# A change to a kernel

A Trainium2 kernel in raw Bass. Each change is traced through the code before it is run; then its result is given, and at the end why.

## The inputs

From the reference program:

~~~python
D_MODEL = 1024
BATCH = 1
SEQ = 512
DEPTH = 1
HEAD_DIM = 64
ATTN_WIDTH = D_MODEL // 2
ATTN_HEADS = ATTN_WIDTH // HEAD_DIM
MOBA_BLOCK = 256
MOBA_TOPK = 3
Q_CHUNK = 64
POOL_WIDTH = D_MODEL // 4
POOL_WINDOWS = (2, 4, 8, 16)
POOL_GROUPS = len(POOL_WINDOWS)
POOL_GROUP_DIM = POOL_WIDTH // POOL_GROUPS
CONV_WIDTH = D_MODEL // 4
CONV_KERNEL = 31
N_BRANCHES = 3
D_FF = -(-8 * D_MODEL // (3 * 256)) * 256
REL_BUCKETS = 32
REL_MAX_DIST = 128
EPS = 1e-6
NEG = -1e30
IN_WIDTH = 3 * ATTN_WIDTH + POOL_WIDTH + 2 * CONV_WIDTH + N_BRANCHES * D_MODEL
IN_SPLITS = [ATTN_WIDTH, 2 * ATTN_WIDTH, 3 * ATTN_WIDTH,
             3 * ATTN_WIDTH + POOL_WIDTH,
             3 * ATTN_WIDTH + POOL_WIDTH + 2 * CONV_WIDTH]
kernel_name = "hybrid_gated_moba_pool_conv_block"
_drawn_inputs = setup_inputs
def setup_inputs(seed: int = 0) -> dict:
    key = jax.random.key(seed)
    ks = jax.random.split(key, 20)
    def nrm(k, shape, s):
        return jax.random.normal(k, shape, jnp.float32) * s
    gd = POOL_GROUP_DIM
    return {
        "x": nrm(ks[0], (BATCH, SEQ, D_MODEL), 1.0),
        "pre_mix_g": 1.0 + nrm(ks[1], (DEPTH, D_MODEL), 0.1),
        "w_in": nrm(ks[2], (DEPTH, D_MODEL, IN_WIDTH), D_MODEL ** -0.5),
        "b_gate": nrm(ks[3], (DEPTH, N_BRANCHES * D_MODEL), 0.1),
        "w_attn_o": nrm(ks[4], (DEPTH, ATTN_WIDTH, D_MODEL), ATTN_WIDTH ** -0.5),
        "rel_bias": nrm(ks[5], (REL_BUCKETS, ATTN_HEADS), 0.5),
        "w_pool_g": nrm(ks[6], (DEPTH, POOL_GROUPS, gd, gd), gd ** -0.5),
        "pool_scale": 1.0 + nrm(ks[7], (DEPTH, POOL_WIDTH), 0.1),
        "w_pool_o": nrm(ks[8], (DEPTH, POOL_WIDTH, D_MODEL), POOL_WIDTH ** -0.5),
        "w_dw": nrm(ks[9], (DEPTH, CONV_KERNEL, CONV_WIDTH), CONV_KERNEL ** -0.5),
        "b_dw": nrm(ks[10], (DEPTH, CONV_WIDTH), 0.02),
        "conv_ln_g": 1.0 + nrm(ks[11], (DEPTH, CONV_WIDTH), 0.1),
        "conv_ln_b": nrm(ks[12], (DEPTH, CONV_WIDTH), 0.02),
        "w_conv_o": nrm(ks[13], (DEPTH, CONV_WIDTH, D_MODEL), CONV_WIDTH ** -0.5),
        "w_out": nrm(ks[14], (DEPTH, D_MODEL, D_MODEL), D_MODEL ** -0.5),
        "post_mix_g": 1.0 + nrm(ks[15], (DEPTH, D_MODEL), 0.1),
        "pre_ffn_g": 1.0 + nrm(ks[16], (DEPTH, D_MODEL), 0.1),
        "w_ffn_in": nrm(ks[17], (DEPTH, D_MODEL, 2 * D_FF), D_MODEL ** -0.5),
        "w_ffn_out": nrm(ks[18], (DEPTH, D_FF, D_MODEL), D_FF ** -0.5),
        "post_ffn_g": 1.0 + nrm(ks[19], (DEPTH, D_MODEL), 0.1),
    }
def setup_inputs(seed=0):
    import zlib
    import numpy as np
    out = dict(_drawn_inputs(seed))
    spreads = {}
    factors = {'b_dw': 2.787, 'conv_ln_b': 6.365}
    for name, (base, spread) in spreads.items():
        noise = np.random.default_rng([zlib.crc32(name.encode()), seed]).standard_normal(out[name].shape)
        drawn = base * np.exp(spread * noise) if base else spread * noise
        out[name] = __import__('jax').numpy.asarray(drawn.astype(out[name].dtype))
    for name, factor in factors.items():
        out[name] = (out[name] * factor).astype(out[name].dtype)
    return out
~~~

## The kernel

This version passes the check below. Parts that the changes do not touch are left out, as marked.

~~~python
import math
from contextlib import ExitStack
import numpy as np
import concourse.bass as bass
from concourse import mybir
F32 = mybir.dt.float32
F32R = mybir.dt.float32r
BF16 = mybir.dt.bfloat16
ALU = mybir.AluOpType
ACT = mybir.ActivationFunctionType
P = 128
SEQ = 512
D_MODEL = 1024
DFF = 2816
TOK = SEQ // P
KT = D_MODEL // P
PAIRS = 4
# ... lines 18 to 23 stand in the diff
CONV_K = 31
CONV_PAD = 32
POOL_PAD = 16
EPS = 1e-6
BIAS_LEN = 640
MASKED = -1e30
FIRST_UNITS = 6
V_UNITS = 4
# ... lines 32 to 41 left out
RING = 3
TOK_HALF = SEQ // 2
K_HALF = KT // 2
# ... lines 45 to 68 left out
C11_MADE, C21_PART, C21_MADE, C22_MADE = 26, 28, 30, 35
def sum_count(which, k, count):
    return which * PIECES + (k + count - 1) // 2 + 1
def down_slot(n):
# ... lines 73 to 80 stand in the diff
def pair_size(p):
    return 2 + PAIR_GATES[p]
def pair_first(p):
    return FIRST_UNITS + V_UNITS + sum(pair_size(m) for m in range(p))
# ... lines 85 to 94 stand in the diff
    base = 16512
    def at(name, kb, shape, dtype=F32):
        return nc.alloc_sbuf_tensor_at(name, [P] + shape, dtype, offset=base + int(kb * 1024))
    raw = at("raw", 0, [RING, 1024])
    w_hi = at("w_hi", 12, [RING, 1024], F32R)
    w_lo = at("w_lo", 24, [RING, 1024], F32R)
    h_hi = at("h_hi", 36, [KT, SEQ], F32R)
    h_lo = at("h_lo", 52, [KT, SEQ], F32R)
# ... lines 103 to 106 left out
    bias_vec = at("bias_vec", 72, [BIAS_LEN])
    junk_x = at("junk_x", 76, [D_MODEL + 8], BF16)
    conv_gate = at("conv_gate", 96, [2, SEQ])
    u_pool = at("u_pool", 190, [2, POOL_PAD + SEQ])
    sum_a = at("sum_a", 194.25, [2, POOL_PAD + SEQ])
    sum_b = at("sum_b", 118, [2, POOL_PAD + SEQ])
# ... lines 113 to 119 stand in the diff
    v_store = at("v_store", 100, [PAIRS, TOK, P])
    o_sum = at("o_sum", 156, [SEQ])
    v_parts = at("v_parts", 158, [2, TOK, P], F32R)
    pT_hi = at("pT_hi", 162, [TOK, SEQ], F32R)
    pT_lo = at("pT_lo", 170, [TOK, SEQ], F32R)
# ... lines 125 to 163 left out
    ident = at("ident", 202, [P])
# ... lines 165 to 168 left out
    vec = at("vec", 206, [V_LEN])
    const = at("const", 206.5, [C_LEN])
    half_bias = at("half_bias", 206.75, [GATES])
    half_dw = at("half_dw", 207, [2 * CONV_K])
# ... lines 173 to 175 left out
    stat = at("stat", 207.34375, [96])
    spare = at("spare", 207.75, [8])
    with ExitStack() as ctx:
        bank = [ctx.enter_context(nc.psum_tensor(f"bank{i}", [P, SEQ], F32)) for i in range(8)]
        def sem(name):
            return ctx.enter_context(nc.semaphore(name))
        raw_full = [sem(f"raw_full{i}") for i in range(RING)]
        x_full = [sem(f"x_full{i}") for i in range(TOK)]
        x1_full = [sem("x1_full0"), sem("x1_full1")]
        gain_full, vec_full, tab_full, pool_w_full = (
            sem("gain_full"), sem("vec_full"), sem("tab_full"), sem("pool_w_full"))
        bias_stored, bias_full, out_stored = sem("bias_stored"), sem("bias_full"), sem("out_stored")
        hi_done, lo_done, unit_done = sem("hi_done"), sem("lo_done"), sem("unit_done")
# ... lines 189 to 196 stand in the diff
        s_full, s_read, exp_done, inv_done, p_ready = (
            sem("s_full"), sem("s_read"), sem("exp_done"), sem("inv_done"), sem("p_ready"))
        t_full, t_hi, t_read = sem("t_full"), sem("t_hi"), sem("t_read")
        vo_full, vo_hi, vo_read = sem("vo_full"), sem("vo_hi"), sem("vo_read")
        v_full, v_kept = sem("v_full"), sem("v_kept")
        o_moved, o_summed = sem("o_moved"), sem("o_summed")
        conv_step, ln_act, ln_dve, ln_mm, ln_rstd, d_done, br_split, br_mm, br_act, br_ready = (
            sem("conv_step"), sem("ln_act"), sem("ln_dve"), sem("ln_mm"), sem("ln_rstd"), sem("d_done"),
            sem("br_split"), sem("br_mm"), sem("br_act"), sem("br_ready"))
        sums_done, sums_scaled = sem("sums_done"), sem("sums_scaled")
        mix_read, mix_part, mix_sum, m_hi, m_lo = sem("mix_read"), sem("mix_part"), sem("mix_sum"), sem("m_hi"), sem("m_lo")
        d0_full, d1_full, yg_done, x1_done, h2_hi, h2_lo, xt2_done = (
            sem("d0_full"), sem("d1_full"), sem("yg_done"), sem("x1_done"), sem("h2_hi"), sem("h2_lo"),
# ... lines 210 to 212 left out
        pair_full = [sem("pair_full0"), sem("pair_full1")]
        w_summed, last_summed, blk_hi_done, blk_lo_done, prod_done = (
            sem("w_summed"), sem("last_summed"), sem("blk_hi_done"), sem("blk_lo_done"), sem("prod_done"))
        part_moved, u22_done, g_sum_done = sem("part_moved"), sem("u22_done"), sem("g_sum_done")
        u4_full, y1_full, c_gained, y_gained, out_ready = (
            sem("u4_full"), sem("y1_full"), sem("c_gained"), sem("y_gained"), sem("out_ready"))
        c22_gained = sem("c22_gained")
        comb_step = [sem("comb_step0"), sem("comb_step1")]
        f_summed, s_hi_done, s_lo_done, p_moved, c_made = (
            sem("f_summed"), sem("s_hi_done"), sem("s_lo_done"), sem("p_moved"), sem("c_made"))
        block = ctx.enter_context(nc.Block())
        x_tiles = x[0].rearrange("(t p) d -> p t d", p=P)
        w_dn_k = w_ffn_out[0].rearrange("(k p) n -> p k n", p=P)
# ... lines 226 to 262 stand in the diff
                        r0, c = (g % 2) * 64, g // 2
                        sp.dma_start(pool_w[r0:r0 + 64, c, r0:r0 + 64], w_pool_g[0, g]).then_inc(pool_w_full, 16)
            for n in range(V_UNITS):
                u = FIRST_UNITS + n
                load(u, u % RING, w_in[COL_V // P + n], whole)
            def pair_loads(p):
                for j in range(pair_size(p)):
                    tile = [COL_Q, COL_K][j] // P + p if j < 2 else COL_GATE // P + first_gate(p) + (j - 2)
                    u = pair_first(p) + j
                    load(u, u % RING, w_in[tile], whole)
                    if j == 4:
                        if p:
# ... lines 275 to 280 stand in the diff
            for m in range(KT):
                u = U_MIX + m
                load(u, u % RING, w_branch[m], whole)
                if m == 3:
                    sp.wait_ge(vo_read, 12)
                    sp.dma_start(x1[:, 0:2, :], x_tiles[:, 0:2, :]).then_inc(x1_full[0], 16)
            for n in range(8):
                u = U_OUT + n
                half, kp = n // 4, n % 4
                load(u, u % RING, w_out[half, kp], whole)
                if n == 7:
                    sp.wait_ge(m_lo, KT)
                    sp.dma_start(gain[:, :], bass.AP(post_mix_g.tensor, 0, [[0, P], [1, D_MODEL]])).then_inc(gain_full, 16)
# ... lines 294 to 340 left out
            for m, t in enumerate((2, 3, 0, 1)):
                for half in range(2):
                    sp.wait_ge(out_ready, 2 * m + half + 1)
                    sp.dma_start(out[0, t * P:(t + 1) * P, half * SEQ:(half + 1) * SEQ],
                                 x1[:, t, half * SEQ:(half + 1) * SEQ]).then_inc(out_stored, 16)
            sp.wait_ge(out_stored, 16 * 2 * TOK)
        @block.gpsimd
        def _(pool):
            pool.memset(ident[:, :], 0.0).then_inc(pool_tick, 1)
            pool.wait_ge(pool_tick, 1)
            pool.affine_select(out=ident[:, :], in_=ident[:, :], compare_op=ALU.not_equal, fill=1.0, base=0,
                               pattern=[[-1, P]], channel_multiplier=1).then_inc(ident_done, 1)
            tick = 1
            pool.memset(bias_vec[0:8, 0:P - 1], 8 * MASKED).then_inc(bias_filled, 1)
            pool.memset(bias_vec[0:8, P - 1:], 8.0).then_inc(bias_filled, 1)
# ... lines 356 to 370 stand in the diff
                span = slice(P - 1 + near, P - 1 + far)
                pool.tensor_scalar(bias_vec[0:8, span], bias_vec[0:8, span], table[0:8, bucket:bucket + 1], None, ALU.mult)\
                    .then_inc(bias_spread, 1)
            n = POOL_PAD + SEQ
            def link(ins):
                nonlocal tick
                ins.then_inc(pool_tick, 1)
                tick += 1
# ... lines 379 to 385 stand in the diff
            pool.tensor_tensor(sum_b[64:P, 1, 15:n], sum_a[64:P, 1, 15:n], sum_a[64:P, 1, 7:n - 8], ALU.add)\
                .then_inc(sums_done, 1)
            comb_count = [0, 0]
            def comb_dma(to, src, rows, chain, add=False):
# ... lines 390 to 392 left out
                if add:
                    pool.dma_start(comb[to, rows, :], src, accum_op=ALU.add).then_inc(comb_step[chain], 16)
# ... lines 395 to 474 left out
        def _(act):
            def hi(u, slot):
                act.wait_ge(raw_full[slot], _raw_count(u, slot))
                if not (isinstance(u, int) and u < RING):
                    act.wait_ge(unit_done, in_ring(u) - RING + 1 if isinstance(u, int) else u)
                act.activation(w_hi[:, ring_slot(u, slot), :], raw[:, slot, :], ACT.Copy).then_inc(hi_done, 1)
            def ring_slot(u, slot):
                return in_ring(u) % RING
            def hi_at(u, slot, hslot, loads, done):
                act.wait_ge(raw_full[slot], loads)
                act.wait_ge(unit_done, done)
                act.activation(w_hi[:, hslot, :], raw[:, slot, :], ACT.Copy).then_inc(hi_done, 1)
            nsq = 0
            over_model = 1.0 / math.sqrt(D_MODEL)
            def square_sum(in_, col, scrap, scale=1.0):
                nonlocal nsq
                if nsq:
# ... lines 492 to 519 stand in the diff
                if t < TOK - 1:
# ... lines 521 to 528 stand in the diff
                act.wait_ge(s_read, 8 * p + i + 1)
                if i >= 2:
                    act.wait_ge(t_full, 8 * p + i - 1)
                act.activation(prob[:, i % 2, 0:w], neg_logit[:, i % 2, 0:w], ACT.Exp, bias=neg_max[:, i:i + 1],
                               scale=-1.0, accum_out=row_sum[:, i:i + 1]).then_inc(exp_done, 1)
            def pT_hi_part(p, i):
# ... lines 535 to 538 left out
                act.activation(pT_hi[:, 0:qt + 1, qt * P:(qt + 1) * P],
                               bank[5 + i % 2][:, 0:(qt + 1) * P].rearrange("p (k c) -> p k c", c=P),
                               ACT.Copy).then_inc(t_hi, 1)
# ... lines 542 to 611 left out
            def branch_steps(j):
# ... lines 613 to 621 left out
                if j == 7:
                    act.wait_ge(ln_dve, 7)
                    for c in range(2):
                        act.activation(conv_acc[:, c, :], conv_acc[:, c, :], ACT.Identity,
                                       scale=vec[:, V_LNG + c:V_LNG + c + 1],
# ... lines 627 to 631 left out
                if j == 8:
                    for c in range(2):
                        act.wait_ge(br_mm, c + 1)
                        act.activation(br_hi[:, 4 + c, :], bank[5 + c][:, :], ACT.Copy,
                                       scale=vec[:, V_PSCALE + c:V_PSCALE + c + 1]).then_inc(br_act, 1)
# ... lines 637 to 643 left out
            def wo_hi_part(n):
                u = U_OUT + n
                half, kp = divmod(n, 4)
# ... lines 647 to 849 left out
        def _(dve):
            def lo(dst, slot, src_hi, count):
                dve.wait_ge(hi_done, count)
                dve.tensor_tensor(dst, src_hi[0], src_hi[1], ALU.subtract).then_inc(lo_done, 1)
            def lo_at(slot, hslot, count):
                lo(w_lo[:, hslot, :], slot, (raw[:, slot, :], w_hi[:, hslot, :].bitcast(F32)), count)
            def lo_int(u):
                lo_at(u % RING, in_ring(u) % RING, u + 1)
            def wo_lo_part(n):
                u = U_OUT + n
                half, kp = divmod(n, 4)
                ks = slice(2 * kp, 2 * kp + 2)
                lo(wo_lo[half][:, ks, :], u % RING, (k2(raw[:, u % RING, :]), wo_hi[half][:, ks, :].bitcast(F32)), u + 1)
            dve.memset(x_tok[:, :, D_MODEL:D_MODEL + 1], math.sqrt(D_MODEL * EPS)).then_inc(eps_put, 1)
            dve.memset(pool_w[:, :, :], 0.0).then_inc(prep_done, 1)
# ... lines 865 to 906 stand in the diff
                for tap in (first, first + 1):
                    for c in range(2):
                        dve.wait_ge(conv_step, 2 * tap + (2 + c - 1))
                        dve.scalar_tensor_tensor(out=conv_acc[:, c, :], in0=u_conv[:, c, tap + 2:tap + 2 + SEQ],
                                                 scalar=half_dw[:, tap + c * CONV_K:tap + c * CONV_K + 1],
                                                 in1=conv_acc[:, c, :], op0=ALU.mult, op1=ALU.add).then_inc(conv_step, 1)
# ... lines 913 to 1001 left out
            def pair_steps(p):
                for j in range(pair_size(p)):
# ... lines 1004 to 1014 left out
                    if j < 2:
                        dve.wait_ge(qk_hi, 2 * p + j + 1)
                        for head, rows in enumerate(HEAD_ROWS):
                            if j == 0:
                                dst, part = q_parts[HEAD_ROWS[1 - head], head, :], q_parts[rows, head, :]
                            else:
                                dst, part = k_lo2[rows, head, :], k_hi2[rows, head, :]
# ... lines 1022 to 1178 left out
            def blocks_lo(n, group, q):
# ... lines 1180 to 1182 left out
                elif group == 1:
                    dst, src, part = blk_lo[:, 1:3, :], w_sum[:, :, :], blk_hi[:, 1:3, :]
                elif group == 2:
                    dst, src, part = blk_lo[:, 3:5, :], raw_pair[:, :, q, 0:SEQ], blk_hi[:, 3:5, :]
                else:
                    dst, src, part = g3_lo[:, :, :], raw_pair[:, :, q, SEQ:], g3_hi[:, :, :]
# ... lines 1189 to 1248 left out
            def s_lo_part(n):
                done = down_split_count(n - 1)
                for m, (ph, k, i, count) in enumerate(down_loads(n)):
                    ks = slice(k, k + count)
                    dve.wait_ge(s_hi_done, done + m + 1)
                    to, part = s_lo[:, n % RING, i:i + count, :], s_hi[:, n % RING, i:i + count, :].bitcast(F32)
# ... lines 1255 to 1294 left out
            def add_x1(c, i, t, half):
                cols, r = slice(half * SEQ, (half + 1) * SEQ), 60 + (t + 2) % TOK
# ... lines 1297 to 1341 left out
        def _(pe):
            def mm3(dst, a_hi, a_lo, b_hi, b_lo, start, stop, resumed=False):
                pe.matmul(dst, a_hi, b_hi, start=start, stop=False, skip_group_check=resumed)
                pe.matmul(dst, a_hi, b_lo, start=False, stop=False, skip_group_check=resumed)
                return pe.matmul(dst, a_lo, b_hi, start=False, stop=stop, skip_group_check=resumed)
            def unit(slot, dst, m_hi_, m_lo_, before_k=None, cols=slice(0, SEQ)):
                for k in range(KT):
                    if before_k:
                        before_k(k)
                    ins = mm3(dst[:, cols], w_hi[:, slot, k * P:(k + 1) * P], w_lo[:, slot, k * P:(k + 1) * P],
# ... lines 1352 to 1398 stand in the diff
                q = slice(qt * P, qt * P + P)
                if i >= 2:
                    pe.wait_ge(s_read, 8 * p + i - 1)
# ... lines 1402 to 1413 left out
            def attend(p, head):
                pe.wait_ge(t_read, 8 * p + 4 * head + 4)
                pe.wait_ge(vo_read, 3 * p + 1 + head)
                for kb in range(TOK):
                    q = slice(kb * P, SEQ)
                    pe.matmul(bank[7][:, q], v_parts[:, head, kb, :], pT_hi[:, kb, q], start=kb == 0, stop=False)
                    ins = pe.matmul(bank[7][:, q], v_parts[:, head, kb, :], pT_lo[:, kb, q], start=False,
                                    stop=kb == TOK - 1)
                ins.then_inc(vo_full, 1)
            def v_unit(n):
                u = FIRST_UNITS + n
# ... lines 1425 to 1433 stand in the diff
                ins.then_inc(unit_done, 1)
            for n in range(V_UNITS):
                v_unit(n)
            def attention_step(p, j):
                last = p == PAIRS - 1
                if last and j == 0:
                    pe.wait_ge(ln_dve, 1)
                    pe.wait_ge(t_read, 8 * p)
                    for n, part in enumerate((t1, t2)):
                        for c in range(2):
                            ins = pe.matmul(bank[5][:, :], mean_w[:, :], part[:, c, :], start=(n + c == 0),
                                            stop=(n + c == 2))
                    ins.then_inc(ln_mm, 1)
                if last and j == 2:
                    pe.wait_ge(ln_dve, 3)
                    for n, part in enumerate((t1, t2)):
                        for c in range(2):
                            ins = pe.matmul(bank[6][:, :], mean_w[:, :], part[:, c, :], start=(n + c == 0),
# ... lines 1452 to 1458 stand in the diff
                    scores(p, 1)
                if j == 3:
                    scores(p, 2)
# ... lines 1462 to 1503 left out
            def pair_steps(p):
                for j in range(pair_size(p)):
                    u = pair_first(p) + j
                    pe.wait_ge(lo_done, u + 1)
                    pe.wait_ge(*pair_unit_freed(p, j - RING))
                    unit(u % RING, bank[unit_bank(u)], h_hi, h_lo).then_inc(unit_done, 1)
                    if p and pair_size(p - 1) + j < PAIR_STEPS:
# ... lines 1511 to 1516 stand in the diff
                u = U_MIX + m
                pe.wait_ge(lo_done, u + 1)
                if m == 0:
# ... lines 1520 to 1526 stand in the diff
                    if m == 0 and i:
                        pe.wait_ge(br_ready, 1 + i)
                    for k in ks:
                        ins = mm3(bank[MIX_BANK[m % 2] + i][:, :], w_hi[:, u % RING, k * P:(k + 1) * P],
                                  w_lo[:, u % RING, k * P:(k + 1) * P], br_hi[:, k, :], br_lo[:, k, :],
                                  k == ks[0], k == ks[-1])
                ins.then_inc(unit_done, 1)
            def out_tile(half, t, ks):
                dst = bank[(D0, D1)[half][t]]
                for k in ks:
                    if half == 0 and t == 0:
                        pe.wait_ge(m_lo, k + 1)
                    if t == 0 and k % 2 == 0:
                        pe.wait_ge(lo_done, U_OUT + 4 * half + k // 2 + 1)
                    ts = slice(t * P, (t + 1) * P)
                    ins = mm3(dst[:, :], h_hi[:, k, ts], h_lo[:, k, ts], wo_hi[half][:, k, :], wo_lo[half][:, k, :],
# ... lines 1543 to 1549 stand in the diff
                ins.then_inc(xt2_done, 1)
            pe.wait_ge(mix_read, KT - 1)
            out_tile(0, 0, range(0, 6))
# ... lines 1553 to 1583 left out
            def product(block, lhs, b, first):
                w1, w2 = (blk_hi[:, block, :], blk_lo[:, block, :]) if block < 5 else (g3_hi[:, block - 5, :], g3_lo[:, block - 5, :])
# ... lines 1586 to 1628 left out
            def down(n, i, ph, k, t):
                slot, ts, ws = down_slot(n), slice(t * P, (t + 1) * P), slice(i * SEQ, (i + 1) * SEQ)
# ... lines 1631 to 1669 left out
V_BANK = 3
# ... lines 1671 to 1678 left out
        for half in range(2):
# ... lines 1680 to 1684 left out
def kernel(**inputs):
    import numpy as _np
    import concourse.bacc as _bacc
    from concourse import mybir as _mybir
    from concourse.bass_utils import run_bass_kernel_spmd as _run
    a = {k: _np.asarray(v) for k, v in inputs.items()}
# ... lines 1691 to 1698 stand in the diff
    w_in = units(a["w_in"][0])
# ... lines 1700 to 1706 stand in the diff
             ("pool_const", pooling_constants())]
    nc = _bacc.Bacc("TRN2", target_bir_lowering=False, num_devices=1)
    arrays, args = {}, []
    for name, value in feeds:
        value = _np.ascontiguousarray(value)
# ... lines 1712 to 1718 left out
~~~

## The check

Each version is built for the chip and then run in the instruction-level simulator with its race detector on. The run must end, and the outputs must be finite and agree with the reference within bounds. A version can fail by a data race, a semaphore race, a deadlock, NaN or inf, wrong values, a read of memory that it has not written, or a refusal by the build. The simulator fills memory that was never written with NaN and refuses most reads of bytes that still belong to an earlier tile.

## Change 1, to the kernel above

~~~diff
--- before.py
+++ after.py
@@ -18,6 +18,7 @@
 HEAD = 64
 ATT = 512
 GATES = 3 * KT
+XG_PARTS = ((0, 1), (1, 2), (2, 4), (4, 6), (6, 8))
 COL_Q, COL_K, COL_V, COL_POOL = 0, ATT, 2 * ATT, 3 * ATT
 COL_CONV = COL_POOL + 256
 COL_GATE = COL_CONV + 512
@@ -73,8 +74,8 @@
     return (n + 1) % RING
 def down_done(ph):
     return ((ph + 1) * FF_HALF - 1) // 2 + 1
-V_PRE, V_GATE, V_PSCALE, V_BDW, V_LNG, V_LNB, V_DW = 0, 8, 32, 34, 36, 38, 40
-V_LEN = 40 + 2 * CONV_K
+V_GATE, V_PSCALE, V_BDW, V_LNG, V_LNB, V_DW = 0, 24, 26, 28, 30, 32
+V_LEN = P
 C_RATIO, C_INV = 0, 32
 C_LEN = 34
 HEAD_ROWS = (slice(0, HEAD), slice(HEAD, P))
@@ -85,10 +86,10 @@
 def first_gate(p):
     return sum(PAIR_GATES[:p])
 def unit_bank(u):
-    return (u if u < FIRST_UNITS else u - V_UNITS) % RING
+    return u if u < FIRST_UNITS else (u - V_UNITS) % RING
 def in_ring(u):
     return u if u < U_OUT else u - 8
-def build(nc, x, w_in, w_branch, w_out, w_ffn_in, w_ffn_out, vecs, post_mix_g, pre_ffn_g, post_ffn_g,
+def build(nc, x, x_cols, w_in, w_branch, w_out, w_ffn_in, w_ffn_out, vecs, post_mix_g, pre_ffn_g, post_ffn_g,
           rel_bias, w_pool_g, pool_const, out):
     comb = nc.dram_tensor("comb", (4, FF_HALF * P, SEQ), F32, kind="Internal").ap()
     bias_scratch = nc.dram_tensor("bias_scratch", (2 * PAIRS, BIAS_LEN), F32, kind="Internal").ap()
@@ -113,7 +114,14 @@
     u_conv = at("u_conv", 124, [2, CONV_PAD + SEQ])
     d_pool = at("d_pool", 140, [2, SEQ])
     conv_acc = at("conv_acc", 144, [2, SEQ])
-    x_tok = at("x_tok", 162, [TOK, D_MODEL + 8])
+    x_tok = at("x_tok", 160, [TOK, D_MODEL + 8])
+    r_cols = at("r_cols", 68, [SEQ])
+    xg = at("xg", 78.25, [KT + KT * SEQ])
+    x_hi_a = at("x_hi_a", 100, [6, SEQ], F32R)
+    x_hi_b = at("x_hi_b", 156, [2, SEQ], F32R)
+    x_lo_a = at("x_lo_a", 178, [4, SEQ], F32R)
+    x_lo_b = at("x_lo_b", 128.5, [4, SEQ], F32R)
+    r_all = at("r_all", 198.5, [SEQ])
     q_parts = at("q_parts", 148, [2, SEQ], F32R)
     k_hi2 = at("k_hi2", 152, [2, SEQ], F32R)
     k_lo2 = at("k_lo2", 112, [2, SEQ], F32R)
@@ -189,8 +197,12 @@
         ident_done, prep_done, pads_done, pool_w_split = (
             sem("ident_done"), sem("prep_done"), sem("pads_done"), sem("pool_w_split"))
         bias_filled, bias_spread = sem("bias_filled"), sem("bias_spread")
-        sq_done, pool_tick, rstd_done, xn_done, xt_done = (
-            sem("sq_done"), sem("pool_tick"), sem("rstd_done"), sem("xn_done"), sem("xt_done"))
+        sq_done, pool_tick, rstd_done, xn_done = sem("sq_done"), sem("pool_tick"), sem("rstd_done"), sem("xn_done")
+        xg_full = [sem(f"xg_full{i}") for i in range(len(XG_PARTS))]
+        raw_half = [sem("raw_half0"), sem("raw_half1")]
+        hi_half, x_hi_done, x_lo_done, xs_done = sem("hi_half"), sem("x_hi_done"), sem("x_lo_done"), sem("xs_done")
+        r_scaled, r_spread, r_turned, r_ready, gate_ready = (
+            sem("r_scaled"), sem("r_spread"), sem("r_turned"), sem("r_ready"), sem("gate_ready"))
         h_hi_done, h_lo_done = sem("h_hi_done"), sem("h_lo_done")
         const_full, low_rest_done, eps_put = sem("const_full"), sem("low_rest_done"), sem("eps_put")
         acc_act, acc_dve, qk_hi, k_zeroed = sem("acc_act"), sem("acc_dve"), sem("qk_hi"), sem("k_zeroed")
@@ -226,37 +238,55 @@
         comb_k = [comb[i].rearrange("(k p) n -> p k n", p=P) for i in range(4)]
         def whole(tile):
             return tile
+        def xs(k):
+            return xg[:, KT + k * SEQ:KT + (k + 1) * SEQ]
+        def x_hi(k):
+            return x_hi_a[:, k, :] if k < 6 else x_hi_b[:, k - 6, :]
+        def x_lo(k):
+            return x_lo_a[:, k, :] if k < 4 else x_lo_b[:, k - 4, :]
         def k2(tile):
             return tile.rearrange("p (k c) -> p k c", k=2)
-        FIRST_FREED = [(acc_act, 1), (acc_dve, 1), (acc_act, 2), (acc_dve, 2), (acc_act, 3), (acc_act, 4)]
         def pair_unit_freed(p, j):
             if j < 0 and p == 0:
-                return FIRST_FREED[j]
+                return acc_dve, FIRST_UNITS
             if j < 0:
                 return pair_unit_freed(p - 1, pair_size(p - 1) + j)
             if j < 2:
-                return acc_dve, 2 + 2 * p + j + 1
-            return acc_act, 4 + first_gate(p) + (j - 2) + 1
+                return acc_dve, FIRST_UNITS + 2 * p + j + 1
+            return acc_act, 2 + first_gate(p) + (j - 2) + 1
         @block.sync
         def _(sp):
             def load(u, slot, src, view):
                 if not (isinstance(u, int) and u < RING):
                     sp.wait_ge(lo_done, u - RING + 1)
                 sp.dma_start(view(raw[:, slot, :]), src).then_inc(raw_full[slot], 16)
+            first = [COL_CONV + 256, COL_CONV, COL_CONV + 384, COL_CONV + 128, COL_POOL, COL_POOL + 128]
+            def half_load(u, half, signal):
+                cols = slice(half * SEQ, (half + 1) * SEQ)
+                sp.dma_start(raw[:, u, cols], w_in[first[u] // P][:, cols]).then_inc(signal, 16)
+            def xg_load(i):
+                k, end = XG_PARTS[i]
+                cols = slice(KT + k * SEQ if k else 0, KT + end * SEQ)
+                sp.dma_start(xg[:, cols], x_cols[:, cols]).then_inc(xg_full[i], 16)
+            half_load(0, 0, raw_half[0])
+            xg_load(0)
+            xg_load(1)
+            half_load(1, 0, raw_half[1])
+            xg_load(2)
+            half_load(0, 1, raw_full[0])
+            half_load(1, 1, raw_full[1])
+            xg_load(3)
+            xg_load(4)
+            load(2, 2, w_in[first[2] // P], whole)
             for t in range(TOK):
                 sp.dma_start(x_tok[:, t, 0:D_MODEL], x[0, t * P:(t + 1) * P, :]).then_inc(x_full[t], 16)
-            first = [COL_CONV + 256, COL_CONV, COL_CONV + 384, COL_CONV + 128, COL_POOL, COL_POOL + 128]
-            sp.dma_start(vec[:, :], vecs).then_inc(vec_full, 16)
-            sp.wait_ge(x_full[1], 16)
-            for u, col in enumerate(first):
-                if u in (RING, RING + 1):
+            for u in range(RING, FIRST_UNITS):
+                if u < RING + 2:
                     sp.wait_ge(low_rest_done, u - RING + 1)
-                load(u, u % RING, w_in[col // P], whole)
+                load(u, u % RING, w_in[first[u] // P], whole)
                 if u == RING + 1:
-                    sp.wait_ge(bias_spread, 32)
-                    sp.dma_start(bias_scratch, bias_vec[0:8, :]).then_inc(bias_stored, 16)
-                if u == 2:
                     sp.dma_start(table[0:8, :], rel_bias).then_inc(tab_full, 16)
+                    sp.dma_start(vec[:, :], vecs).then_inc(vec_full, 16)
                     sp.dma_start(const[:, :], pool_const).then_inc(const_full, 16)
                     sp.wait_ge(prep_done, 1)
                     for g in range(4):
@@ -275,6 +305,8 @@
                             sp.wait_ge(s_read, 8 * p)
                         src = bass.AP(bias_scratch.tensor, p * (2 * BIAS_LEN), [[1, P], [BIAS_LEN, 2], [1, SEQ]])
                         sp.dma_start(bias_h[:, :, :], src).then_inc(bias_full, 16)
+            sp.wait_ge(bias_spread, 32)
+            sp.dma_start(bias_scratch, bias_vec[0:8, :]).then_inc(bias_stored, 16)
             sp.wait_ge(bias_stored, 16)
             for p in range(PAIRS):
                 pair_loads(p)
@@ -356,15 +388,14 @@
             pool.memset(stat[:, 88:96], -0.5).then_inc(pool_tick, 1)
             tick += 1
             pool.wait_ge(pool_tick, tick)
-            for t in range(TOK):
-                pool.wait_ge(sq_done, t + 1)
-                pool.tensor_tensor(stat[:, 8 + t:9 + t], stat[:, t:t + 1], stat[:, 95:96], ALU.pow).then_inc(rstd_done, 1)
             for u in range(2):
                 pool.wait_ge(hi_done, u + 1)
                 pool.tensor_tensor(w_lo[:, u, SEQ:], raw[:, u, SEQ:], w_hi[:, u, SEQ:].bitcast(F32), ALU.subtract)\
                     .then_inc(low_rest_done, 1)
             pool.memset(u_conv[:, :, 0:CONV_PAD], 0.0).then_inc(pads_done, 1)
             pool.memset(u_pool[:, :, 0:POOL_PAD], 0.0).then_inc(pads_done, 1)
+            pool.wait_ge(sq_done, TOK)
+            pool.tensor_tensor(stat[:, 8:12], stat[:, 0:4], stat[:, 88:92], ALU.pow).then_inc(rstd_done, TOK)
             pool.wait_ge(bias_filled, 2)
             pool.wait_ge(tab_full, 16)
             for bucket, near, far in bias_buckets():
@@ -379,7 +410,7 @@
                 pool.wait_ge(pool_tick, tick)
             pool.wait_ge(pads_done, 2)
             for c in range(2):
-                pool.wait_ge(acc_act, 3 + c)
+                pool.wait_ge(acc_dve, 5 + c)
                 link(pool.tensor_tensor(sum_a[:, c, 1:n], u_pool[:, c, 1:n], u_pool[:, c, 0:n - 1], ALU.add))
                 link(pool.tensor_tensor(sum_b[:, c, 3:n], sum_a[:, c, 3:n], sum_a[:, c, 1:n - 2], ALU.add))
             link(pool.tensor_tensor(sum_a[:, 1, 7:n], sum_b[:, 1, 7:n], sum_b[:, 1, 3:n - 4], ALU.add))
@@ -492,28 +523,50 @@
                     act.wait_ge(sq_done, nsq)
                 nsq += 1
                 act.activation(scrap, in_, ACT.Square, scale=scale, accum_out=stat[:, col:col + 1]).then_inc(sq_done, 1)
+            def half_hi(u):
+                act.wait_ge(raw_half[u], 16)
+                act.activation(w_hi[:, u, 0:SEQ], raw[:, u, 0:SEQ], ACT.Copy).then_inc(hi_half, 1)
+            def rest_hi(u):
+                act.wait_ge(raw_full[u], 16)
+                act.activation(w_hi[:, u, SEQ:], raw[:, u, SEQ:], ACT.Copy).then_inc(hi_done, 1)
+            def x_hi_part(i):
+                act.wait_ge(xg_full[i], 16)
+                for k in range(*XG_PARTS[i]):
+                    act.activation(x_hi(k), xs(k), ACT.Copy, scale=xg[:, k:k + 1]).then_inc(x_hi_done, 1)
+            half_hi(0)
+            x_hi_part(0)
+            x_hi_part(1)
+            half_hi(1)
+            x_hi_part(2)
+            rest_hi(0)
+            rest_hi(1)
+            x_hi_part(3)
+            x_hi_part(4)
+            hi(2, 2)
             for t in range(TOK):
                 act.wait_ge(x_full[t], 16)
                 if t == 0:
                     act.wait_ge(eps_put, 1)
                 square_sum(x_tok[:, t, 0:D_MODEL + 1], t, junk_x[:, 0:D_MODEL + 1])
-            hi(0, 0)
-            act.wait_ge(vec_full, 16)
-            for k in range(KT):
-                act.wait_ge(xt_done, TOK + k)
-                act.activation(h_hi[:, k, :], bank[k][:, :], ACT.Copy, scale=vec[:, V_PRE + k:V_PRE + k + 1])\
-                   .then_inc(h_hi_done, 1)
-            hi(1, 1)
+            hi(3, 0)
+            hi(4, 1)
+            act.wait_ge(r_turned, 1)
+            act.activation(r_all[:, :], bank[7][:, :], ACT.Copy).then_inc(r_ready, 1)
+            for c in range(2):
+                act.wait_ge(acc_dve, c + 1)
+                act.activation(conv_gate[:, c, :], conv_gate[:, c, :], ACT.Tanh, scale=0.5).then_inc(acc_act, 1)
+            def h_hi_part(k):
+                act.wait_ge(xs_done, k + 1)
+                act.activation(h_hi[:, k, :], xs(k), ACT.Copy).then_inc(h_hi_done, 1)
+            hi(5, 2)
+            for k in range(K_HALF):
+                h_hi_part(k)
+            hi(6, 0)
+            for k in range(K_HALF, KT):
+                h_hi_part(k)
+            hi(7, 1)
             act.wait_ge(pool_w_full, 64)
             act.activation(pool_w_hi[:, :, :], pool_w[:, :, :], ACT.Copy).then_inc(pool_w_split, 1)
-            for u in range(FIRST_UNITS):
-                hi(u + 2, (u + 2) % RING)
-                if u in (0, 2):
-                    act.wait_ge(unit_done, u + 1)
-                    act.activation(conv_gate[:, u // 2, :], bank[u % RING][:, :], ACT.Tanh, scale=0.5).then_inc(acc_act, 1)
-                if u >= 4:
-                    act.wait_ge(unit_done, u + 1)
-                    act.activation(u_pool[:, u - 4, POOL_PAD:], bank[u % RING][:, :], ACT.Copy).then_inc(acc_act, 1)
             for n in range(V_UNITS):
                 hi(FIRST_UNITS + n + 2, (FIRST_UNITS + n + 2) % RING)
             for t in range(TOK):
@@ -521,8 +574,8 @@
                     act.wait_ge(v_full, t + 1)
                 else:
                     act.wait_ge(unit_done, FIRST_UNITS + V_UNITS)
-                act.activation(v_store[:, :, t, :], bank[V_BANK + t][:, :].rearrange("p (a c) -> p a c", c=P), ACT.Copy)\
-                   .then_inc(v_kept, 1)
+                act.activation(v_store[:, :, t, :], bank[V_BANK + t][:, :].rearrange("p (a c) -> p a c", c=P), ACT.Copy,
+                               scale=stat[:, 4 + t:5 + t]).then_inc(v_kept, 1)
             act.wait_ge(v_kept, TOK)
             def exp(p, i):
                 w = (i % 4 + 1) * P
@@ -865,42 +918,83 @@
             dve.memset(mean_w[:, :].bitcast(F32), 1.0 / 256).then_inc(prep_done, 1)
             for head in range(2):
                 dve.memset(k_lo2[HEAD_ROWS[1 - head], head, :].bitcast(F32), 0.0).then_inc(k_zeroed, 1)
-            for t in range(TOK):
-                dve.wait_ge(rstd_done, t + 1)
-                dve.tensor_scalar(x_tok[:, t, 0:D_MODEL], x_tok[:, t, 0:D_MODEL], stat[:, 8 + t:9 + t],
-                                  math.sqrt(D_MODEL), ALU.mult, ALU.mult).then_inc(xn_done, 1)
             def lo_first_half(u):
-                lo(w_lo[:, u, 0:SEQ], u, (raw[:, u, 0:SEQ], w_hi[:, u, 0:SEQ].bitcast(F32)), u + 1)
+                dve.wait_ge(hi_half, u + 1)
+                dve.tensor_tensor(w_lo[:, u, 0:SEQ], raw[:, u, 0:SEQ], w_hi[:, u, 0:SEQ].bitcast(F32), ALU.subtract)\
+                   .then_inc(lo_done, 1)
+            def x_lo_part(k):
+                dve.wait_ge(x_hi_done, k + 1)
+                dve.scalar_tensor_tensor(out=x_lo(k), in0=xs(k), scalar=xg[:, k:k + 1], in1=x_hi(k).bitcast(F32),
+                                         op0=ALU.mult, op1=ALU.subtract).then_inc(x_lo_done, 1)
             lo_first_half(0)
+            x_lo_part(0)
+            x_lo_part(1)
+            lo_first_half(1)
+            for k in range(2, KT):
+                x_lo_part(k)
+            lo_int(2)
+            dve.wait_ge(rstd_done, TOK)
+            dve.tensor_scalar(stat[:, 4:8], stat[:, 8:12], math.sqrt(D_MODEL), None, ALU.mult).then_inc(r_scaled, 1)
+            dve.wait_ge(r_scaled, 1)
+            dve.tensor_copy(r_cols[:, :].rearrange("p (t c) -> p t c", c=P),
+                            stat[:, 4:8].rearrange("p (t c) -> p t c", c=1).to_broadcast([P, TOK, P])).then_inc(r_spread, 1)
+            lo_int(3)
+            lo_int(4)
+            def gate_scale(c):
+                dve.wait_ge(unit_done, 2 * c + 1)
+                dve.tensor_tensor(conv_gate[:, c, :], bank[2 * c][:, :], r_all[:, :], ALU.mult).then_inc(acc_dve, 1)
+            def glu(c):
+                dve.wait_ge(acc_act, c + 1)
+                dve.scalar_tensor_tensor(out=conv_gate[:, c, :], in0=conv_gate[:, c, :], scalar=1.0, in1=r_all[:, :],
+                                         op0=ALU.add, op1=ALU.mult).then_inc(gate_ready, 1)
+                dve.wait_ge(gate_ready, c + 1)
+                dve.wait_ge(unit_done, 2 * c + 2)
+                dve.tensor_tensor(u_conv[:, c, CONV_PAD:], conv_gate[:, c, :], bank[2 * c + 1][:, :], ALU.mult)\
+                   .then_inc(acc_dve, 1)
+            def pool_scale(c):
+                dve.wait_ge(unit_done, 4 + c + 1)
+                dve.tensor_tensor(u_pool[:, c, POOL_PAD:], bank[4 + c][:, :], r_all[:, :], ALU.mult).then_inc(acc_dve, 1)
+            def scale_x(k):
+                dve.scalar_tensor_tensor(out=xs(k), in0=xs(k), scalar=xg[:, k:k + 1], in1=r_all[:, :],
+                                         op0=ALU.mult, op1=ALU.mult).then_inc(xs_done, 1)
+            def h_lo_part(k):
+                dve.wait_ge(h_hi_done, k + 1)
+                dve.tensor_tensor(h_lo[:, k, :], xs(k), h_hi[:, k, :].bitcast(F32), ALU.subtract).then_inc(h_lo_done, 1)
+            dve.wait_ge(r_ready, 1)
+            gate_scale(0)
+            gate_scale(1)
+            scale_x(0)
+            scale_x(1)
+            glu(0)
+            lo_int(5)
+            scale_x(2)
+            scale_x(3)
+            glu(1)
+            lo_int(6)
+            for k in range(K_HALF, KT):
+                scale_x(k)
+            pool_scale(0)
             dve.wait_ge(vec_full, 16)
-            for k in range(KT):
-                dve.wait_ge(h_hi_done, k + 1)
-                dve.scalar_tensor_tensor(out=h_lo[:, k, :], in0=bank[k][:, :], scalar=vec[:, V_PRE + k:V_PRE + k + 1],
-                                         in1=h_hi[:, k, :].bitcast(F32), op0=ALU.mult, op1=ALU.subtract)\
-                   .then_inc(h_lo_done, 1)
-            lo_first_half(1)
             dve.tensor_scalar(half_bias[:, :], vec[:, V_GATE:V_GATE + GATES], 0.5, None, ALU.mult).then_inc(prep_done, 1)
             dve.tensor_scalar(half_dw[:, :], vec[:, V_DW:V_DW + 2 * CONV_K], 0.5, None, ALU.mult).then_inc(prep_done, 1)
+            lo_int(7)
+            pool_scale(1)
             dve.wait_ge(pool_w_split, 1)
             dve.tensor_tensor(pool_w_lo[:, :, :], pool_w[:, :, :], pool_w_hi[:, :, :].bitcast(F32), ALU.subtract)\
                .then_inc(pool_w_split, 1)
-            for u in range(FIRST_UNITS):
-                lo_int(u + 2)
-                if u in (1, 3):
-                    c = u // 2
-                    dve.wait_ge(unit_done, u + 1)
-                    dve.wait_ge(acc_act, c + 1)
-                    dve.scalar_tensor_tensor(out=u_conv[:, c, CONV_PAD:], in0=conv_gate[:, c, :], scalar=1.0,
-                                             in1=bank[u % RING][:, :], op0=ALU.add, op1=ALU.mult).then_inc(acc_dve, 1)
-                if u == 4:
-                    dve.wait_ge(acc_dve, 2)
-                    dve.wait_ge(prep_done, 4)
-                    for c in range(2):
-                        w = c * CONV_K + CONV_K - 1
-                        dve.tensor_scalar(conv_acc[:, c, :], u_conv[:, c, CONV_PAD:], half_dw[:, w:w + 1],
-                                          vec[:, V_BDW + c:V_BDW + c + 1], ALU.mult, ALU.add).then_inc(conv_step, 1)
-            for n in range(V_UNITS):
-                lo_int(FIRST_UNITS + n + 2)
+            dve.wait_ge(acc_dve, 4)
+            dve.wait_ge(prep_done, 4)
+            for c in range(2):
+                w = c * CONV_K + CONV_K - 1
+                dve.tensor_scalar(conv_acc[:, c, :], u_conv[:, c, CONV_PAD:], half_dw[:, w:w + 1],
+                                  vec[:, V_BDW + c:V_BDW + c + 1], ALU.mult, ALU.add).then_inc(conv_step, 1)
+            for k in range(K_HALF):
+                h_lo_part(k)
+            lo_int(8)
+            for k in range(K_HALF, KT):
+                h_lo_part(k)
+            for u in range(9, FIRST_UNITS + V_UNITS + 2):
+                lo_int(u)
             dve.wait_ge(pads_done, 2)
             dve.wait_ge(const_full, 16)
             def taps(first):
@@ -1352,47 +1446,47 @@
                               m_hi_[:, k, cols], m_lo_[:, k, cols], k == 0, k == KT - 1)
                 return ins
             pe.wait_ge(ident_done, 1)
-            def turn_tile(t, k):
-                return pe.transpose(bank[k][:, t * P:(t + 1) * P], x_tok[:, t, k * P:(k + 1) * P], ident[:, :])
-            for t in range(TOK):
-                if t != 1:
-                    for _ in range(3 if t else 27):
-                        pe.transpose(bank[5][:, SEQ - P:SEQ], ident[:, :], ident[:, :])
-                pe.wait_ge(xn_done, t + 1)
-                for k in range(KT):
-                    ins = turn_tile(t, k)
-                    if t == TOK - 1:
-                        if k == KT - 1:
-                            for _ in range(7):
-                                ins = turn_tile(t, k)
-                        ins.then_inc(xt_done, 1)
-                if t < TOK - 1:
-                    ins.then_inc(xt_done, 1)
-            def first_k(k):
-                pe.wait_ge(h_lo_done, k + 1)
-                if k == KT // 2:
-                    pe.wait_ge(low_rest_done, 1)
-            def high_parts_first(u):
-                pe.wait_ge(hi_done, u + 1)
-                for k in range(KT):
-                    w1 = w_hi[:, u % RING, k * P:(k + 1) * P]
-                    pe.matmul(bank[u % RING][:, :], w1, h_hi[:, k, :], start=k == 0, stop=False)
-                    pe.matmul(bank[u % RING][:, :], w1, h_lo[:, k, :], start=False, stop=False)
+            for _ in range(15):
+                pe.transpose(bank[7][:, 0:P], ident[:, :], ident[:, :])
+            def first_product(u, k):
+                ws = slice(k * P, (k + 1) * P)
+                return mm3(bank[u][:, :], w_hi[:, u, ws], w_lo[:, u, ws], x_hi(k), x_lo(k), k == 0, k == KT - 1)
+            def very_first():
+                pe.wait_ge(hi_half, 1)
+                pe.wait_ge(x_hi_done, 1)
+                pe.matmul(bank[0][:, :], w_hi[:, 0, 0:P], x_hi(0), start=True, stop=False)
+                pe.wait_ge(lo_done, 1)
+                pe.matmul(bank[0][:, :], w_lo[:, 0, 0:P], x_hi(0), start=False, stop=False)
+                pe.wait_ge(x_lo_done, 1)
+                pe.matmul(bank[0][:, :], w_hi[:, 0, 0:P], x_lo(0), start=False, stop=False)
+            for part in range(0, KT, 2):
+                for u in range(2):
+                    if part == 0 and u == 1:
+                        pe.wait_ge(lo_done, 2)
+                    if part == K_HALF:
+                        pe.wait_ge(low_rest_done, u + 1)
+                    for k in (part, part + 1):
+                        if u == 0:
+                            if k == 0:
+                                very_first()
+                                continue
+                            pe.wait_ge(x_lo_done, k + 1)
+                        ins = first_product(u, k)
+                    if part == KT - 2:
+                        ins.then_inc(unit_done, 1)
+            for u in range(2, FIRST_UNITS):
                 pe.wait_ge(lo_done, u + 1)
                 for k in range(KT):
-                    if k == KT // 2:
-                        pe.wait_ge(low_rest_done, u + 1)
-                    ins = pe.matmul(bank[u % RING][:, :], w_lo[:, u % RING, k * P:(k + 1) * P], h_hi[:, k, :],
-                                    start=False, stop=k == KT - 1)
-                return ins
-            for u in range(FIRST_UNITS):
-                if u == 1:
-                    high_parts_first(u).then_inc(unit_done, 1)
-                    continue
-                pe.wait_ge(lo_done, u + 1)
-                if u >= RING:
-                    pe.wait_ge(*FIRST_FREED[u - RING])
-                unit(u % RING, bank[u % RING], h_hi, h_lo, before_k=None if u else first_k).then_inc(unit_done, 1)
+                    ws = slice(k * P, (k + 1) * P)
+                    ins = mm3(bank[u][:, :], w_hi[:, u % RING, ws], w_lo[:, u % RING, ws], x_hi(k), x_lo(k), k == 0,
+                              k == KT - 1)
+                ins.then_inc(unit_done, 1)
+                if u == 2:
+                    pe.wait_ge(r_spread, 1)
+                    for t in range(TOK):
+                        ts = slice(t * P, (t + 1) * P)
+                        ins = pe.transpose(bank[7][:, ts], r_cols[:, ts], ident[:, :])
+                    ins.then_inc(r_turned, 1)
             def scores(p, i):
                 head, qt = divmod(i, 4)
                 w = (qt + 1) * P
@@ -1425,9 +1519,11 @@
                 pe.wait_ge(lo_done, u + 1)
                 for t in range(TOK):
                     ts = slice(t * P, (t + 1) * P)
+                    if n == 0 and V_BANK + t < FIRST_UNITS:
+                        pe.wait_ge(acc_dve, V_BANK + t + 1)
                     for i in range(2):
                         k, cols = 2 * n + i, slice(i * SEQ, (i + 1) * SEQ)
-                        ins = mm3(bank[V_BANK + t][:, :], h_hi[:, k, ts], h_lo[:, k, ts], w_hi[:, u % RING, cols],
+                        ins = mm3(bank[V_BANK + t][:, :], x_hi(k)[:, ts], x_lo(k)[:, ts], w_hi[:, u % RING, cols],
                                   w_lo[:, u % RING, cols], k == 0, k == KT - 1)
                     if n == V_UNITS - 1 and t < TOK - 1:
                         ins.then_inc(v_full, 1)
@@ -1452,7 +1548,7 @@
                                             stop=(n + c == 2))
                     ins.then_inc(ln_mm, 1)
                 if j == 2:
-                    pe.wait_ge(acc_dve, 2 * p + 4)
+                    pe.wait_ge(acc_dve, FIRST_UNITS + 2 * p + 2)
                     if p == 0:
                         pe.wait_ge(v_kept, TOK)
                     scores(p, 0)
@@ -1511,6 +1607,7 @@
                         attention_step(p - 1, pair_size(p - 1) + j)
                     attention_step(p, j)
             pe.wait_ge(k_zeroed, 2)
+            pe.wait_ge(h_lo_done, KT)
             for p in range(PAIRS):
                 pair_steps(p)
             for m in range(KT):
@@ -1520,7 +1617,7 @@
                     pe.wait_ge(s_read, 32)
                     pe.wait_ge(vo_read, 12)
                 elif m == 1:
-                    pe.wait_ge(acc_act, 4 + GATES)
+                    pe.wait_ge(acc_act, 2 + GATES)
                 else:
                     pe.wait_ge(mix_read, m - 1)
                 for i, ks in enumerate((range(0, 4), range(4, 6), range(6, 8))):
@@ -1543,7 +1640,7 @@
                               k == 0, k == KT - 1)
                 return ins
             def turn_x1(t):
-                pe.wait_ge(xn_done, TOK + t + 1)
+                pe.wait_ge(xn_done, t + 1)
                 for k in range(KT):
                     b = bank[(D0[t], D1[t])[k // 4]]
                     ins = pe.transpose(b[:, k % 4 * P:(k % 4 + 1) * P], xn[:, t % 2, k * P:(k + 1) * P], ident[:, :])
@@ -1691,8 +1788,11 @@
     def columns(v):
         return v.reshape(-1, P).T
     vecs = _np.concatenate(
-        [columns(a["pre_mix_g"][0]), columns(a["b_gate"][0]), columns(a["pool_scale"][0]), columns(a["b_dw"][0]),
-         columns(a["conv_ln_g"][0]), columns(a["conv_ln_b"][0]), a["w_dw"][0].T[:P], a["w_dw"][0].T[P:]], axis=1)
+        [columns(a["b_gate"][0]), columns(a["pool_scale"][0]), columns(a["b_dw"][0]),
+         columns(a["conv_ln_g"][0]), columns(a["conv_ln_b"][0]), a["w_dw"][0].T[:P], a["w_dw"][0].T[P:],
+         _np.zeros((P, V_LEN - 32 - 2 * CONV_K), _np.float32)], axis=1)
+    x_cols = _np.concatenate([columns(a["pre_mix_g"][0]),
+                              a["x"][0].T.reshape(KT, P, SEQ).transpose(1, 0, 2).reshape(P, KT * SEQ)], axis=1)
     w_branch = _np.concatenate([a["w_attn_o"][0], a["w_pool_o"][0], a["w_conv_o"][0]], axis=0)
     def units(w):
         return w.reshape(KT, P, -1, P).transpose(2, 1, 0, 3).reshape(-1, P, KT * P)
@@ -1700,7 +1800,7 @@
     w_v = a["w_in"][0][:, COL_V:COL_POOL].reshape(V_UNITS, 2, P, ATT).transpose(0, 2, 1, 3).reshape(V_UNITS, P, KT * P)
     w_in[COL_V // P:COL_POOL // P] = w_v
     w_out = a["w_out"][0].reshape(TOK, 2, P, 2, SEQ).transpose(3, 0, 2, 1, 4).reshape(2, TOK, P, 2 * SEQ)
-    feeds = [("x", a["x"]), ("w_in", w_in), ("w_branch", units(w_branch)), ("w_out", w_out),
+    feeds = [("x", a["x"]), ("x_cols", x_cols), ("w_in", w_in), ("w_branch", units(w_branch)), ("w_out", w_out),
              ("w_ffn_in", units(a["w_ffn_in"][0])), ("w_ffn_out", a["w_ffn_out"]), ("vecs", vecs),
              ("post_mix_g", a["post_mix_g"]), ("pre_ffn_g", a["pre_ffn_g"]), ("post_ffn_g", a["post_ffn_g"]),
              ("rel_bias", a["rel_bias"].T), ("w_pool_g", a["w_pool_g"]),
~~~

### Trace

1. Hunks in order.
 - Constants: `XG_PARTS`; `V_PRE` dropped, `V_LEN = P`.
 - `unit_bank(u)` returns u for u < 6. `build` gains `x_cols`.
 - New buffers: `r_cols`, `xg`, `x_hi_a/b`, `x_lo_a/b`, `r_all`; `x_tok` moves to 160.
 - `xt_done` removed; `xg_full`, `raw_half`, `hi_half`, `x_hi_done`, `x_lo_done`, `xs_done`, `r_*` and `gate_ready` added.
 - SP: half loads, xg loads, bias store moved later.
 - Pool: one `pow` over four columns, `then_inc(rstd_done, TOK)`; `sum_a` waits on `acc_dve`.
 - ACT: new opening, v evacuation scaled by stat 4..7.
 - DVE: new opening through `lo_int(11)`.
 - PE: banks 0 to 5 for the first units, r transposed in bank 7, V units on x_hi/x_lo, shifted counts.
 - Host: `vecs`, `x_cols`, feeds.

2. Do the new buffers overlap live ones? In KiB:
 - r_cols 68–70, bias_vec 72–74.5, junk_x 76–78.02.
 - xg has 4104 floats, 78.25–94.28. conv_gate 96–100, x_hi_a 100–112, k_lo2 112–116.
 - sum_b 118–122.13, u_conv 124–128.25, x_lo_b 128.5–136.5, d_pool 140, conv_acc 144, q_parts 148, k_hi2 152–156.
 - x_hi_b 156–160, x_tok 160–176.13, x_lo_a 178–186, u_pool 190–194.13, sum_a 194.25–198.38, r_all 198.5–200.5, ident 202.
 - vec 206–206.5 ends where const begins.
 The printed early buffers are disjoint. Addresses in lines 125–163 are left out.

3. v_store is 100–108 and shares bytes with x_hi_a[0..3]. ACT writes it after `v_full` 1, which comes from PE at n=3, t=0. The remaining V matmuls read k = 6, 7, so x_hi_b. The last reads of k 0..3 are at n = 0, 1, and matmuls complete in order. Closed. o_sum and v_parts share x_hi_b and x_tok bytes; their writers are in left-out lines.

4. First weights. `half_load(0, 0)` gives raw_half[0] 16 and `half_load(0, 1)` gives raw_full[0] 16. hi_half reaches 1 and 2; `rest_hi` makes hi_done 1 and 2; `hi(2, 2)` makes 3. lo_done: first halves 1 and 2, `lo_int(2)` 3, matching its wait for hi_done 3. Pool writes the upper halves after hi_done u+1. Load 3 overwrites raw[0] after low_rest_done 1 and lo_done 1, which cover all four readers. Load 4 needs 2 and 2, load 5 needs lo_done 3. Closed.

5. Are xg columns present before use? Part 0 is columns 0..519, holding the eight gains and xs(0). Parts 1 to 4 cover k=1, 2–3, 4–5, 6–7. ACT waits on each xg_full[i]; DVE reads xs(k) after x_hi_done k+1, hence after the DMA. PE waits x_lo_done k+1 on unit 0, and unit 1 follows it in each part. At part 4 `low_rest_done` u+1 covers upper halves. Start is at k=0 in separate banks 0 and 1, so interleaving clears no other group's bits. unit_done becomes 1 and 2 at part 6.

6. Does the r chain deadlock? ACT squares four tiles after `hi(2, 2)`, making sq_done 4. Pool is past the low rests by then and raises rstd_done by 4. DVE writes stat[:, 4:8], waits r_scaled, fills r_cols. PE finishes unit 2 with lo_done 3, waits r_spread and transposes into bank 7. ACT has first done hi(3) (unit_done 1) and hi(4) (unit_done 2), then waits r_turned. No cycle.

7. Values of r: r_cols[p, t·128+c] is r of token 128t+p, so after each transpose every partition holds r along the free dimension. V banks have tokens on partitions, and scale stat[:, 4+t] fits. The value branch is (tanh+1)·r·bank, with the half left in half_dw; h becomes x·g·r. Scaling after a linear projection gives the reference product.

8. Can the increment of 4 be refused? The Trainium skill's overview says compute semaphores increment by 1. It keeps rstd_done at four for later waits. No printed line shows the builder rejecting a larger count. This stays an open risk; the count itself satisfies `wait_ge(rstd_done, TOK)`.

9. Middle of DVE: `gate_scale(0)` needs unit_done 1, `gate_scale(1)` 3; ACT tanh needs acc_dve 1, 2. `glu(0)` needs acc_act 1, and its in-place result is waited through gate_ready. `lo_int(5)` needs hi(5), which follows both tanhs and unit_done 3. `glu(1)` needs unit_done 4; PE has lo_done 4 already. hi(6) follows h_hi 0..3, whose xs_done 1..4 precede `lo_int(6)` on DVE. `lo_int(7)` needs hi(7), which follows h_hi 4..7 and needs xs_done 8, issued earlier, and unit_done 5. `pool_scale(1)` needs unit_done 6, whose lo_done 6 has been reached. No cycle.

10. Bank release. acc_dve order is gate 1, 2, glu 3, 4, pool 5, 6. V waits: bank 3 for 4, bank 4 for 5, bank 5 for 6; bank 6 is fresh. Pair 0 waits acc_dve 6, covering banks 0, 1, 2. Bank 7's reader ACT precedes later use through r_ready. Pool reads u_pool[c] at acc_dve 5+c, correct.

11. Last trips: ACT performs hi 8, 9, 10, 11; DVE lo 8 and then 9, 10, 11, as before. hi(9) needs unit_done 7, the first V unit, which needs lo_done 7 and acc_dve 6; both come earlier. h_lo completes before lo 9, and PE waits `h_lo_done` KT before pairs. Conv start waits acc_dve 4 and prep_done 4 (two memsets, half_bias, half_dw).

12. Shifted totals: acc_dve base 2 to 6, waits `2 * p + 4` to `2p + 8`; acc_act base 4 to 2, `4 + GATES` to `2 + GATES`. xn_done loses TOK and turn_x1 drops TOK. Consistent; other uses, if any, are in left-out lines.

13. bias_h for pair 0 loads after lo_done 12, which implies only unit_done 9, so the fourth V unit may still read x_hi_b and x_lo_b[2..3]. Its address is left out. The moved bias store waits bias_spread 32, which needs tab_full, already issued. xg is free by lo_done 12, since h_lo precedes it. No printed overlap.

14. Host: vecs is 32+62+34 = 128 columns; x_cols is 8+4096; feed order matches `build`.

15. Nothing printed leads to a failure. The riskiest new access is the v_store write over x_hi_a, closed by `v_full` arriving only in the k = 6, 7 unit. What remains is left-out addresses and the increment of 4. The forecast is a pass.

Verdict before the run: it passes the check (chance of passing: 79 in 100).

### Result

The version passed the check. It also gave the right result on a Trainium2 chip.

## Why change 1 passed

A near version failed with a data race:

~~~text
RaceCondition: Single-core race (core 0)
WRITE(x_lo_a_72) without proper synchronization with prior op WRITE(x_tok_67) which is DVE instruction #1, but this WRITE is only synchronized with DVE instructions through #0.
Prior Instruction I-1807 : DVE Memset out=[dt.float32@x_tok_67_set+1024:[[4128, 128], [1032, 4]]] mode=Const constant=1023611503  update:S[eps_put]++1
[cut]
~~~

From that version to this one:

~~~diff
--- before.py
+++ after.py
@@ -115,5 +115,5 @@
     d_pool = at("d_pool", 140, [2, SEQ])
     conv_acc = at("conv_acc", 144, [2, SEQ])
-    x_tok = at("x_tok", 162, [TOK, D_MODEL + 8])
+    x_tok = at("x_tok", 160, [TOK, D_MODEL + 8])
     r_cols = at("r_cols", 68, [SEQ])
     xg = at("xg", 78.25, [KT + KT * SEQ])
~~~

The tight place is the space between `x_tok` and the new `x_lo_a`. `x_tok` holds 4 × 1032 floats per partition, 16512 bytes or 16.125 KiB. With `at("x_tok", 160, ...)` it ends at 176.125 KiB, below `x_lo_a` at 178.

At 162, as in the near version, it ends at 178.125 and shares 128 bytes with `x_lo_a`. The eps column of tile 3 is float 3 × 1032 + 1024 = 4120, byte 16480, so it lies at 178.09375 KiB: float 24 of `x_lo(0)`. The message names this pair: the DVE memset of column 1024, `update:S[eps_put]++1`, then a DVE write of `x_lo_a`. No wait on DVE for `eps_put` is printed between them. `x_lo_part(0)` waits on `x_hi_done`, and ACT waits for `eps_put` only later, before the squares.

The deciding rule comes from the message: two DVE writes of the same bytes need synchronization even though both are on one engine. The Vector engine page of the Trainium skill likewise denies that program order makes a same-engine read-after-write safe. The overlap would also let `x_lo(0)` replace tile 3's eps value before ACT squares it; that effect is not run. At 160 the bytes are disjoint, so no order is needed.

The trace in hindsight. The forecast was right. Step 2 decided it: it lists `x_tok` at 160–176.13 and `x_lo_a` at 178–186, which recounts correctly, though it does not single out this gap as the close one. Step 8's doubt is settled for this kernel: `then_inc(rstd_done, TOK)` was accepted and ran on the chip. Steps 2, 3, 12 and 13 left addresses, later writers or other uses to left-out lines; the pass shows no failure there, but the lines remain unseen. Step 10's later use of bank 7 also rests on left-out lines.

To carry over. When a change places new buffers by hand beside an old one, add up the old one's padded size in bytes, including columns written by a separate memset, and check that no new buffer above it starts before its end, unless the two are never live together and their accesses are synchronized.
